# A change to a kernel

A Trainium2 kernel in raw Bass. Each change is traced through the code before it is run; then its result is given, and at the end why.

## The inputs

From the reference program:

~~~python
D_MODEL = 1024
BATCH = 1
SEQ = 512
DEPTH = 2
DEC_BATCH = 8
DEC_SEQ = 8
PAST_LEN = 4096
PAGE_SIZE = 128
EXPAND = 2
D_MIX = EXPAND * D_MODEL
HEAD_DIM = 64
H_A = D_MIX // (2 * HEAD_DIM)
H_B = D_MIX // (2 * HEAD_DIM)
H_KV_B = 2
R_B = H_B // H_KV_B
A_PATTERNS = ((128, 1), (512, 4), (2048, 16))
A_WINDOW = 2048
CMP_BLOCK = 32
CMP_HIDDEN = 128
SLC_BLOCK = 64
SLC_TOPN = 16
SLC_QBLOCK = 64
WIN_B = 512
WIN_QBLOCK = 128
C_DK = 128
C_DV = 128
H_C = D_MIX // C_DK
C_CHUNK = 64
N_EVEN = (DEPTH + 1) // 2
N_ODD = DEPTH // 2
ALPHA = (2 * DEPTH) ** 0.25
BETA = (8 * DEPTH) ** -0.25
SCALE = HEAD_DIM ** -0.5
LN_EPS = 1e-5
RMS_EPS = 1e-6
NEG = -1e30
FORCE = 1e4
AB_SIZES = (H_A * HEAD_DIM,) * 4 + (H_B * HEAD_DIM,) + (H_KV_B * HEAD_DIM,) * 6 + (H_B * HEAD_DIM, 3 * H_B)
AB_COLS = sum(AB_SIZES)
AB_OFFSETS = tuple(int(o) for o in np.cumsum(AB_SIZES)[:-1])
AB_VALUE_SLOTS = (2, 6, 8, 10)
kernel_name = 'hybrid_dilated_nsa_hgrn2_step'
~~~

The reference program's inputs, by name, type and shape:

~~~text
x_prompt: float32 [1, 512, 1024]
x_sample: float32 [8, 8, 1024]
cache_a_k: float32 [1, 8, 2048, 16, 64]
cache_a_v: float32 [1, 8, 2048, 16, 64]
cache_b_cmp_k: float32 [1, 320, 128, 2, 64]
cache_b_cmp_v: float32 [1, 320, 128, 2, 64]
cache_b_slc_k: float32 [1, 320, 128, 2, 64]
cache_b_slc_v: float32 [1, 320, 128, 2, 64]
cache_b_win_k: float32 [1, 8, 512, 2, 64]
cache_b_win_v: float32 [1, 8, 512, 2, 64]
state_c: float32 [1, 8, 16, 128, 128]
page_table: int32 [8, 32]
w_in_ab: float32 [1, 1024, 6960]
w_out_ab: float32 [1, 2048, 1024]
cmp_pe_k: float32 [1, 32, 64]
cmp_w1_k: float32 [1, 2048, 128]
cmp_w2_k: float32 [1, 128, 64]
cmp_pe_v: float32 [1, 32, 64]
cmp_w1_v: float32 [1, 2048, 128]
cmp_w2_v: float32 [1, 128, 64]
w_in_c: float32 [1, 1024, 8192]
c_norm_g: float32 [1, 2048]
w_out_c: float32 [1, 2048, 1024]
lb_param: float32 [2, 2048]
ln_g: float32 [2, 1024]
ln_b: float32 [2, 1024]
~~~

## The kernel

This version passes the check below. Parts that the changes do not touch are left out, as marked.

~~~python
from contextlib import ExitStack
import numpy as np
import concourse.bass as bass
from concourse import mybir
ALU = mybir.AluOpType
ACT = mybir.ActivationFunctionType
AX_X = mybir.AxisListType.X
F32 = mybir.dt.float32
I32 = mybir.dt.int32
U32 = mybir.dt.uint32
P = 128
D_MODEL = 1024
KD = D_MODEL // P
SEQ = 512
NB = 8
NT = 8
TS = NB * NT
TOK = SEQ + TS
TILES = SEQ // P
HD = 64
HA = 16
HB = 16
# ... lines 23 to 28 left out
CB = 32
# ... lines 30 to 43 left out
KC, VC, KS, VS, KW, VW = 5120, 5248, 5376, 5504, 5632, 5760
GB, GL, AB_COLS = 5888, 6912, 6960
# ... lines 46 to 53 left out
    kept, last = None, None
# ... lines 55 to 62 left out
        Space.last = self
# ... lines 64 to 67 left out
    def sb(self, name, shape, dt=F32):
        return self.stack.enter_context(self.nc.sbuf_tensor(f"{self.tag}_{name}", shape, dt))
    def bank(self, name, shape=(P, 512)):
# ... lines 71 to 76 left out
def turn_tokens(nc, rows, xT, ident, ident_in, page_loads, page_rows, ahead):
    with Space(nc, "t0") as s:
        x = s.sb("x", [P, TILES + 1, D_MODEL])
        turned = [s.bank(f"turned{b}", (P, 4, P)) for b in range(4)]
        x_ready = [s.sem(f"x_ready{m}") for m in range(TILES + 1)]
        turn_done, copied, ident_ready, pages_ready = (s.sem(n) for n in ("turn_done", "copied", "ident_ready", "pages_ready"))
        with nc.Block() as block:
# ... lines 84 to 108 left out
            def _(dve):
# ... lines 110 to 118 left out
                nc.vector.tensor_scalar(idx[:, :], pages[:, :], float(per), rest[:, 0:1], ALU.mult, ALU.add).then_inc(copied, 1)
                dve.wait_ge(copied, 2 * len(rows) + 1)
AB_UNITS = ([("b", KC, 408, 0, 0), ("b", KC + 408, 360, 0, 1)] + [("k", KA + 512 * i, 512, 0, i) for i in range(2)]
# ... lines 122 to 126 left out
    kind, c0, n, which, i = unit
    if kind in "qg" and which == 1:
# ... lines 129 to 133 left out
def project_ab(nc, xT, main, main_in, w_in, z, qT, gT, kv, kv_b, sgl, cmp_weights, pe_bias, pTc, vd, zs, ident, d, moved):
# ... lines 135 to 149 left out
        kind, c0, n, which, i = AB_UNITS[u]
        if kind in "qg" and which == 1:
# ... lines 152 to 167 left out
    with Space(nc, "pab") as s:
# ... lines 169 to 175 left out
        sc = gT[1][:, 0:2, :].rearrange("p a (b h n) -> p (a b) h n", b=2, h=HB)
# ... lines 177 to 180 left out
        same, diag = s.sb("same", [PBLK, P]), s.sb("diag", [P, HG])
# ... lines 182 to 184 left out
        turned, blocks_read, hid_done, h_ready, hid_read, m_done, kc_ready, vc_ready = (
            s.sem(n) for n in ("turned", "blocks_read", "hid_done", "h_ready", "hid_read", "m_done", "kc_ready", "vc_ready"))
        s_done, v_done, exp_in, exp_out, gate_ready, p_ready, t_done, line_sem = (
            s.sem(n) for n in ("s_done", "v_done", "exp_in", "exp_out", "gate_ready", "p_ready", "t_done", "line"))
        other_in, slot_in = s.sem("other_in"), [s.sem(f"slot_in{u}") for u in range(2)]
        PRODUCTS, ACT_READS, DVE_READS, SUMS = 8, 3, 5, 4
        pe_done, act_read, dve_read, sums, tokens = (s.sem(n) for n in ("pe_done", "act_read", "dve_read", "sums", "tokens"))
# ... lines 192 to 195 left out
        with nc.Block() as block:
# ... lines 197 to 213 left out
            def _(pe):
# ... lines 215 to 257 left out
                def turn_weights():
                    pe.wait_ge(p_ready, 1)
                    for g in range(KVB):
# ... lines 261 to 263 left out
                        last.then_inc(t_done, 1)
# ... lines 265 to 333 left out
            def places(u):
                kind, c0, cols, which, i = AB_UNITS[u]
# ... lines 336 to 344 left out
            def _(act):
                def silu(u):
                    at = 64 * u + KVB * PBLK
                    act.wait_ge(hid_done, u + 1)
                    nc.scalar.copy(pe_bias[u][:, :], bC[2][:, at:at + 1]).then_inc(hid_read, 1)
                    act.wait_ge(hid_read, u + 1)
                    nc.scalar.activation(h[:, u, :], bC[2][:, 64 * u:at], ACT.Silu, bias=pe_bias[u][:, :]).then_inc(h_ready, 1)
                def gates(u):
                    kind, c0, cols, which, i = AB_UNITS[u]
# ... lines 354 to 357 left out
                for u in range(NU):
# ... lines 359 to 364 left out
                    nc.scalar.copy(zs[u % 2][:, 0:n], bZ[:, 0:n]).then_inc(act_read, 1)
                    if u == 11:
                        act.wait_ge(exp_in, 1)
                        nc.scalar.activation(sc[:, :, :, :], sc[:, :, :, :], ACT.Exp).then_inc(exp_out, 1)
# ... lines 369 to 385 left out
            def _(dve):
# ... lines 387 to 399 left out
                def after(u, i):
# ... lines 401 to 442 left out
                    if (u, i) == (11, 4):
                        nc.vector.tensor_tensor(scf, scf, denf.unsqueeze(2).broadcast_to(flat), ALU.mult).then_inc(p_ready, 1)
                    if (u, i) == (12, 3):
                        for g in range(KVB):
                            dve.wait_ge(t_done, g + 1)
# ... lines 448 to 452 left out
                for u in range(NU):
                    (C11, C12, C21, C22), part, scale = places(u)
                    p0, d0 = PRODUCTS * u, DVE_READS * u
                    def add(out, bank, more):
                        nc.vector.scalar_tensor_tensor(out=out, in0=part(bank), scalar=scale, in1=more, op0=ALU.mult, op1=ALU.add).then_inc(dve_read, 1)
# ... lines 458 to 526 left out
class Norm:
# ... lines 528 to 541 left out
    STEPS = 8
    def vector(self, dve, line, m, n, x, acc):
        nc = self.nc
        for half in range(2):
            c = slice(512 * half, 512 * half + 512)
            line(nc.vector.scalar_tensor_tensor(out=self.r[0:n, c], in0=x[0:n, c], scalar=ALPHA,
                                                in1=acc[half][0:n, :], op0=ALU.mult, op1=ALU.add))
            line(nc.vector.bn_stats(self.stats[0:n, half, :], self.r[0:n, c]))
        line(nc.vector.bn_aggr(self.mv[0:n, :], self.stats[0:n, :, :]))
        nc.vector.tensor_scalar(self.rstd[0:n, 0:1], self.mv[0:n, 1:2], LN_EPS, None, ALU.add).then_inc(self.var_ready, 1)
        dve.wait_ge(self.std_ready, m + 1)
        line(nc.vector.reciprocal(self.rstd[0:n, 0:1], self.rstd[0:n, 1:2]))
        line(nc.vector.tensor_scalar(self.r[0:n, :], self.r[0:n, :], self.mv[0:n, 0:1], self.rstd[0:n, 0:1],
                                     ALU.subtract, ALU.mult))
        line(nc.vector.tensor_tensor(self.r[0:n, :], self.r[0:n, :], self.gain[0:n, :], ALU.mult))
    def scalar(self, act, m, n):
        act.wait_ge(self.var_ready, m + 1)
        self.nc.scalar.activation(self.rstd[0:n, 1:2], self.rstd[0:n, 0:1], ACT.Sqrt).then_inc(self.std_ready, 1)
def attend_prompt(nc, qT, gT, kv, kv_b, sgl, pTc, vd, ident, bias_p, out, finish, ahead):
# ... lines 561 to 573 stand in the diff
        bO = [s.bank(f"bO{u}") for u in range(2)]
        bias_in = [s.sem(f"bias_in{u}") for u in range(2)]
        t_done, t_read = ([s.sem(f"{n}{h}") for h in range(2)] for n in ("t_done", "t_read"))
        s_done, s_read, exp_done, den_ready, p_ready, key_ready, pv_done, o_read = (
# ... lines 578 to 603 stand in the diff
                def store(grp):
                    sp.wait_ge(o_read, grp + 1)
                    sp.dma_start(out[grp], gT[grp // 8][:, grp % 8, :]).then_inc(stored, 16)
                for grp in range(16):
                    if grp >= 2:
                        sp.wait_ge(s_read, 8 * (grp - 1 if grp - 2 < 8 else 8 + 2 * (grp - 9)))
                    sp.dma_start(bias[grp % 2][:, :, :], bias_p[grp]).then_inc(bias_in[grp % 2], 16)
                    if grp == 2:
# ... lines 612 to 618 stand in the diff
            @block.tensor
            def _(pe):
# ... lines 621 to 627 stand in the diff
                            pe.wait_ge(s_read, 2 * (i - 2) + h + 1)
# ... lines 629 to 684 stand in the diff
                            act.wait_ge(s_read, 2 * i + h + 1)
                            at = sc[i % RING][h][:, 0:cols]
                            nc.scalar.activation(at, at, ACT.Exp, bias=nmax[:, i % RING, h:h + 1], scale=-1.0,
                                                 accum_out=den[:, i % RING, h:h + 1]).then_inc(exp_done, 1)
                    ku = keys_step(i)
                    if ku is not None:
                        act.wait_ge(t_done[0], keys_place[ku] + 1)
                        if ku >= 2 and ku < 8:
                            act.wait_ge(s_done, 8 * (ku - 1))
# ... lines 694 to 713 stand in the diff
                            if i >= RING:
                                dve.wait_ge(t_done[h], (place[i - RING] if h == 0 else i - RING) + 1)
                            nc.vector.tensor_tensor_reduce(out=sc[i % RING][h][:, 0:cols], in0=bS[i % 2][h][:, 0:cols],
                                                           in1=bias[grp % 2][:, h, SEQ - cols:SEQ], scale=-1.0, scalar=3e38,
# ... lines 718 to 740 stand in the diff
                for i in range(NJ):
                    u, m, cols = job(i)
                    kind, p, grp = UNITS[u]
                    pool.wait_ge(den_ready, i + 1)
                    for h in range(2):
                        at = sc[i % RING][h][:, 0:cols]
                        c = {"A": 0, "S": HB, "W": 2 * HB}[kind] + h * RB + p
                        gate = 1.0 if kind == "A" else sgl[:, m, c:c + 1]
                        nc.gpsimd.tensor_scalar(at, at, rden[:, i % RING, h:h + 1], gate, ALU.mult, ALU.mult).then_inc(p_ready, 1)
                finish(pool)
    def out_stored(sp):
        sp.wait_ge(stored, 16 * 16)
    return out_stored
def merge_ahead(h, w_rows, ahead):
    return ([(ahead[:, k * D_MODEL:(k + 1) * D_MODEL], w_rows[k * P:(k + 1) * P, :]) for k in range(MERGE_W)]
            + [(ahead[:, MERGE_W * D_MODEL + k * SEQ:MERGE_W * D_MODEL + (k + 1) * SEQ], h[k]) for k in range(MERGE_H)])
MERGE_W, MERGE_H = 3, 2
def merge(nc, h, z, o_a, o_cmp, o_slc, o_win, x_prompt, x_sample, w_out, ln_g, ln_b, x1, x1T, ident, arena, ahead_in, rows_stored, loads, next_weights, kept_rows, kept_in):
    n, rows = TS, slice(SEQ, TOK)
    with Space(nc, "mab") as s:
# ... lines 761 to 770 left out
        acc_s, turned = s.bank("acc_s"), [s.bank(f"turned{b}", (P, 4, P)) for b in range(3)]
# ... lines 772 to 777 left out
        ORDER = (0, 1, TILES, 2, 3)
        with nc.Block() as block:
            @block.sync
            def _(sp):
# ... lines 782 to 801 left out
                def keep_rows(i):
                    m = ORDER[i]
# ... lines 804 to 812 left out
            def _(act):
# ... lines 814 to 816 left out
                for b in range(4):
                    act.wait_ge(turn_done, b + 1)
                    nc.scalar.copy(hs[:, 4 * b:4 * b + 4, :], turned[b % 3][:, :, 0:n]).then_inc(turn_copied, 1)
                def turn_in(i):
                    m = ORDER[i]
                    k = P if m < TILES else n
                    for half in range(2):
                        f = 4 + 2 * i + half
                        act.wait_ge(turn_done, f + 1)
                        nc.scalar.copy(x1T[:, 4 * half:4 * half + 4, m * P:m * P + k], turned[f % 3][:, :, 0:k]).then_inc(turn_copied, 1)
# ... lines 827 to 829 left out
                nc.scalar.copy(y2[:, :], acc_s[n:P, :]).then_inc(y2_ready, 1)
# ... lines 831 to 838 left out
            def _(pool):
                pool.wait_ge(sig_ready, 2)
                Line(pool, pool_line)(nc.gpsimd.tensor_tensor(sig[:, 0, :], sig[:, 0, :], ins[:, 0, :], ALU.mult))
                nc.gpsimd.tensor_tensor(ins[:, 2, :], ins[:, 2, :], sig[:, 0, :], ALU.mult).then_inc(ha_ready, 1)
            @block.vector
            def _(dve):
# ... lines 845 to 852 left out
                nc.vector.tensor_tensor(ins[:, 1, :].rearrange("p (r g d) -> p g r d", g=KVB, d=HD),
                                        ins[:, 3, :].rearrange("p (g r d) -> p g r d", g=KVB, d=HD),
                                        sig[:, 1, :].rearrange("p (g r d) -> p g r d", g=KVB, d=HD), ALU.mult).then_inc(hb_ready, 1)
# ... lines 856 to 867 left out
            def _(pe):
                def place(f):
# ... lines 870 to 880 left out
                def turn(i):
                    m = ORDER[i]
                    k = P if m < TILES else n
                    pe.wait_ge(normed, i + 1)
                    for half in range(2):
                        bank = place(4 + 2 * i + half)
                        for j in range(4):
                            c = (4 * half + j) * P
                            last = nc.tensor.transpose(bank[:, j, 0:k], x1[0:k, m, c:c + P], ident[0:k, 0:k])
                        last.then_inc(turn_done, 1)
# ... lines 891 to 931 left out
def attend_sample_a(nc, z, cache_k, cache_v, o, on, ident, consts, arena, ring_in, new_in_ring, next_rows, idx, spare_in):
    NP, NF, NK, RING = HA // 2, 5, 10, 13
    KEYS = NK * P + NT
    QUAD = 4 * NT
    (kc, kl), (vc, vl) = cache_parts(cache_k), cache_parts(cache_v)
    with Space(nc, "sa") as s:
# ... lines 938 to 945 left out
        sc = [s.sb(f"sc{u}", [P, KEYS]) for u in range(2)]
        pT, pT_new = s.sb("pT", [P, NK, P]), s.sb("pT_new", [NT, P])
        bias, own = s.sb("bias", [P, KEYS]), s.sb("own", [P, 4, HD])
        nmax3, nmax, den, rden = s.sb("nmax3", [P, 3]), s.sb("nmax", [P, 1]), s.sb("den", [P, 1]), s.sb("rden", [P, 1])
        wide = s.sb("wide", [P, 4, HD])
        bT = [s.bank(f"bT{w}") for w in range(4)]
        bS = [s.bank(f"bS{i}") for i in range(3)]
        bO = s.bank("bO")
        slot_in = ring_in + [s.sem(f"slot_in{i}") for i in range(NF, RING)]
        new_in, copied = ([s.sem(f"{n}{u}") for u in range(2)] for n in ("new_in", "copied"))
        stored = [s.pool_dma_sem(f"stored{u}") for u in range(2)]
        bias_ready, zeroed, turned, scored, s_read, max_ready, exp_done = (
            s.sem(n) for n in ("bias_ready", "zeroed", "turned", "scored", "s_read", "max_ready", "exp_done"))
        den_ready, weighed, o_read, wide_ready, on_ready = (s.sem(n) for n in ("den_ready", "weighed", "o_read", "wide_ready", "on_ready"))
# ... lines 960 to 962 left out
        place = {part: at for at, part in enumerate(parts)}
# ... lines 964 to 975 left out
        with nc.Block() as block:
            @block.sync
            def _(sp):
                def load(at):
# ... lines 980 to 986 left out
                    if f < 4:
                        sp.dma_start(slot[:, :, :], big[b, :, 2 * f:2 * f + 2, :]).then_inc(slot_in[at % RING], 16)
                    else:
                        sp.dma_start(slot[:, :, :].rearrange("p r c -> p (r c)"), last[b, 96:128, 1, :, :]).then_inc(slot_in[at % RING], 16)
# ... lines 991 to 994 left out
                sp.dma_start(own[:, :, :].rearrange("p h d -> p (h d)"), consts["own_head"]).then_inc(bias_ready, 16)
# ... lines 996 to 1018 left out
            def _(pe):
# ... lines 1020 to 1023 left out
                def keys(b, f):
                    at = place[b, f]
                    pe.wait_ge(slot_in[at % RING], 16 * (at // RING) + 16)
# ... lines 1027 to 1034 left out
                def scores(b, f):
                    for e in range(2):
                        pe.wait_ge(copied[e], copies(key_fill(b, f, 3), e))
                    if b >= 1 and f % 2 == 0:
                        pe.wait_ge(s_read, 3 * (b - 1) + f // 2 + 1)
                    for half in range(2):
                        for c in range(4):
                            j, rows = 2 * c + half, slice(QUAD * c, QUAD * (c + 1))
                            last = nc.tensor.matmul(bS[f // 2][rows, 2 * P * (f % 2):2 * P * (f % 2 + 1)], q_own[:, b, j, :],
                                                    kT[(NF * b + f) % 3][:, j, :], start=(half == 0), stop=(half == 1))
                    if f == NF - 1:
                        for half in range(2):
                            for c in range(4):
                                j, rows = 2 * c + half, slice(QUAD * c, QUAD * (c + 1))
                                last = nc.tensor.matmul(bS[2][rows, 2 * P:2 * P + NT], q_own[:, b, j, :],
                                                        kT_new[:, j, b * NT:(b + 1) * NT], start=(half == 0), stop=(half == 1))
                    last.then_inc(scored, 1)
                def turn_weights(b):
                    pe.wait_ge(exp_done, b + 1)
# ... lines 1054 to 1060 left out
                def weigh(b):
                    for e in range(2):
                        pe.wait_ge(copied[e], copies(weight_fill(b, 2), e))
                    pe.wait_ge(new_in[b % 2], 16 * (b // 2) + 16)
                    if b >= 1:
                        pe.wait_ge(o_read, b)
                    for c in range(4):
                        rows, cols = slice(QUAD * c, QUAD * (c + 1)), slice(4 * HD * c, 4 * HD * (c + 1))
                        nc.tensor.matmul(bO[rows, 0:4 * HD], pT_new[:, rows], v_new[b % 2][:, cols], start=True, stop=False)
                    for f in range(NF):
                        at = place[b, NF + f]
                        pe.wait_ge(slot_in[at % RING], 16 * (at // RING) + 16)
                        for t in range(2):
                            for c in range(4):
                                rows, cols = slice(QUAD * c, QUAD * (c + 1)), slice(4 * HD * c, 4 * HD * (c + 1))
                                last = nc.tensor.matmul(bO[rows, 0:4 * HD], pT[:, 2 * f + t, rows], ring[at % RING][:, t, cols],
                                                        start=False, stop=(f == NF - 1 and t == 1))
                        last.then_inc(weighed, 1)
# ... lines 1079 to 1095 left out
            def copy_key(eng, copy, e, b, f):
                for i in range(4):
                    n = key_fill(b, f, i)
                    if n % 2 == e:
# ... lines 1100 to 1102 left out
                        copy(kT[(NF * b + f) % 3][:, 2 * i:2 * i + 2, :].rearrange("p j k -> p (j k)"), bT[n % 4][:, :]).then_inc(copied[e], 1)
# ... lines 1104 to 1116 left out
            def _(act):
                act.wait_ge(turned, 1)
                nc.scalar.copy(kT_new[:, :, :].rearrange("p j t -> p (j t)"), bT[0][:, :]).then_inc(copied[0], 1)
                for b in range(NB + 1):
                    for f in range(NF):
                        if b < NB:
                            copy_key(act, nc.scalar.copy, 0, b, f)
                        if f == 1 and b >= 1:
                            act.wait_ge(max_ready, b)
                            nc.scalar.activation(sc[(b - 1) % 2][:, :], sc[(b - 1) % 2][:, :], ACT.Exp, bias=nmax[:, :], scale=-1.0,
                                                 accum_out=den[:, :]).then_inc(exp_done, 1)
# ... lines 1128 to 1130 left out
            def _(dve):
# ... lines 1132 to 1138 left out
                def outputs(b):
                    dve.wait_ge(exp_done, b + 1)
# ... lines 1141 to 1143 left out
                    nc.vector.scalar_tensor_tensor(out=wide[:, :, :], in0=bO[:, 0:4 * HD].rearrange("p (h d) -> p h d", d=HD),
                                                   scalar=rden[:, :], in1=own[:, :, :], op0=ALU.mult, op1=ALU.mult).then_inc(o_read, 1)
                    dve.wait_ge(o_read, b + 1)
# ... lines 1147 to 1160 left out
                for b in range(NB + 1):
                    for f in range(NF):
# ... lines 1163 to 1168 left out
                        if f == 0 and b >= 1:
                            add_bias(b - 1, 2)
                            dve.wait_ge(s_read, 3 * b)
                            if b >= 2:
                                dve.wait_ge(exp_done, b - 1)
# ... lines 1174 to 1182 left out
def compress_sample(nc, z, pools, idx, weights, pe_bias, x, x_in, kc, vc, next_rows, first, first_in, qd, kT_new, loads, ident):
    NCHUNK, NU, FILLS = CB * HD // P, 2 * NB, 8
    ON_ACT = (2, 4, 6)
    pool_rows = [p.rearrange("e n (s c) g d -> (e n s) (c g d)", c=CB) for p in pools]
    with Space(nc, "cmp") as s:
# ... lines 1188 to 1194 left out
        bT, bH, bM = [s.bank(f"bT{u}") for u in range(4)], [s.bank(f"bH{u}") for u in range(2)], [s.bank(f"bM{u}") for u in range(2)]
        w_in, grouped, copied = ([s.sem(f"{n}{u}") for u in range(2)] for n in ("w_in", "grouped", "copied"))
        turned, h_done, h_ready, m_done, m_read = (s.sem(n) for n in ("turned", "h_done", "h_ready", "m_done", "m_read"))
# ... lines 1198 to 1204 left out
        with nc.Block() as block:
# ... lines 1206 to 1220 left out
            def _(pool):
                def gather(i):
                    b, u = divmod(i, 2)
                    pool.indirect_dma_start(x[u][:, :, :].rearrange("p c k -> p (c k)"), None, pool_rows[u],
                                            bass.IndirectOffsetOnAxis(ap=idx[:, b:b + 1], axis=0)).then_inc(x_in[u], 16)
# ... lines 1226 to 1295 left out
            def turn_in(engine, copy, i, f):
# ... lines 1297 to 1300 left out
                copy(xT[i % 2][:, 2 * f:2 * f + 2, :, :].rearrange("p k g n -> p (k g n)"), bT[f % 4][:, :]).then_inc(copied[e], 1)
# ... lines 1302 to 1347 left out
def attend_sample_b(nc, z, pools, idx, win_k, win_v, first, first_in, second, kc, vc, qd, kT_new, consts, const_ready, o_cmp, o_slc, o_win, ident, ahead):
    NKT, TC, GONE = CB, 8, -2e4
    NOLD = NKT * P
    pool_rows = [p.rearrange("e n (s c) g d -> (e n s) (c g d)", c=CB) for p in pools]
    wk, wv = (c.rearrange("e b (p c) g d -> (e b) p c (g d)", c=4) for c in (win_k, win_v))
    with Space(nc, "sb") as s:
        xk, xv = ([x, y] for x, y in zip(first, second))
# ... lines 1355 to 1357 left out
        sc, sc_w, pc = s.sb("sc", [P, NOLD + NT]), s.sb("sc_w", [P, 4 * P + NT]), s.sb("pc", [P, P])
        pT = [s.sb(f"pT{u}", [P, 4, P]) for u in range(4)]
# ... lines 1360 to 1369 left out
        bT, bS = [s.bank(f"bT{u}") for u in range(3)], [s.bank(f"bS{u}") for u in range(3)]
        bM, bO = s.bank("bM"), s.bank("bO")
        w_in, copied = ([s.sem(f"{n}{u}") for u in range(2)] for n in ("w_in", "copied"))
        stored = [s.pool_dma_sem(f"stored{u}") for u in range(2)]
        xk_in, xv_in = ([sem, s.pool_dma_sem(n)] for sem, n in zip(first_in, ("xk1_in", "xv1_in")))
        turned, scored, s_read, weighed, o_done, o_read = (
            s.sem(n) for n in ("turned", "scored", "s_read", "weighed", "o_done", "o_read"))
        c_done, cmax_ready, c_exp, pc_ready, g_done, sel_read, ad_ready, bd_ready = (
            s.sem(n) for n in ("c_done", "cmax_ready", "c_exp", "pc_ready", "g_done", "sel_read", "ad_ready", "bd_ready"))
        max_ready, exp_done, line_sem = (s.sem(n) for n in ("max_ready", "exp_done", "line"))
        fills = []
        for b in range(-1, NB + 1):
            mine, before, after = 0 <= b < NB, b >= 1, b + 1 < NB
            for kind, j in (("K", 0), ("K", 1), ("K", 2), ("P", 0), ("K", 3), ("P", 1), ("K", 4), ("P", 2), ("K", 5), ("Pc", 0),
                            ("P", 3), ("K", 6), ("P", 4), ("K", 7), ("P", 5), ("W", 0), ("P", 6), ("P", 7), ("Pw", 0), ("Pn", 0)):
                if kind in "KW" and mine:
                    fills.append((kind, b, j, int(kind == "K" and j in (0, 1, 2, 3, 5, 7))))
# ... lines 1387 to 1390 left out
        number = {f[:3]: n for n, f in enumerate(fills)}
        engine = [f[3] for f in fills]
# ... lines 1393 to 1397 left out
        with nc.Block() as block:
            @block.sync
            def _(sp):
                def load(b):
# ... lines 1402 to 1406 left out
                    for j, c in enumerate((VS, VW)):
                        sp.dma_start(v_new[u][:, j, :], z[SEQ + b * NT:SEQ + (b + 1) * NT, c:c + P]).then_inc(w_in[u], 16)
                def store(b):
                    sp.wait_ge(o_read, b + 1)
                    for j, dst in enumerate((o_cmp, o_slc, o_win)):
                        sp.dma_start(dst[SEQ + b * NT:SEQ + (b + 1) * NT, :].rearrange("t (h d) -> h t d", d=HD),
                                     ob[b % 2][:, j, :]).then_inc(stored[b % 2], 16)
                for b in range(NB):
                    load(b)
                    if b == 1:
                        s.clear_last(sp)
                    if b >= 2:
                        store(b - 2)
                ahead(sp)
                for b in (NB - 2, NB - 1):
                    store(b)
            @block.gpsimd
            def _(pool):
                def gather(b, x, rows, ready):
                    pool.indirect_dma_start(x[b % 2][:, :, :].rearrange("p c k -> p (c k)"), None, rows,
                                            bass.IndirectOffsetOnAxis(ap=idx[:, b:b + 1], axis=0)).then_inc(ready[b % 2], 16)
# ... lines 1428 to 1447 stand in the diff
            def _(pe):
                def begin(n):
                    if n >= 3:
                        e, count = copies(n - 3)
                        pe.wait_ge(copied[e], count)
                    return bT[n % 3]
                def wait_copy(*fill):
                    e, count = copies(number[fill])
                    pe.wait_ge(copied[e], count)
                def own(b):
                    return qd[:, b, :, :, :].rearrange("p g r t -> p (g r t)")
                def blocks(b):
                    if b >= 1:
                        pe.wait_ge(sel_read, b)
                    nc.tensor.matmul(bM[:, 0:P], own(b), kc[:, b, :], start=True, stop=True).then_inc(c_done, 1)
                def groups(b):
                    pe.wait_ge(pc_ready, b + 1)
                    nc.tensor.matmul(bM[:, P:2 * P], group[:, :], pc[:, :], start=True, stop=True).then_inc(g_done, 1)
                    bank = begin(number["Pc", b, 0])
                    nc.tensor.transpose(bank[:, 0:P], pc[:, :], ident[:, :]).then_inc(turned, 1)
                def keys(b, j):
                    if j == 0:
                        pe.wait_ge(xk_in[b % 2], 16 * (b // 2) + 16)
                    bank = begin(number["K", b, j])
                    for t in range(4):
                        last = nc.tensor.transpose(bank[:, t * P:(t + 1) * P], xk[b % 2][:, 4 * j + t, :], ident[:, :])
                    last.then_inc(turned, 1)
                def window_keys(b):
                    pe.wait_ge(w_in[b % 2], 64 * (b // 2) + 64)
                    bank = begin(number["W", b, 0])
# ... lines 1478 to 1480 left out
                def scores(b, j):
                    n = score_no(b, j)
                    if n >= 3:
                        pe.wait_ge(s_read, n - 2)
                    bank = bS[n % 3]
                    if j == "n":
                        for i in range(2):
                            last = nc.tensor.matmul(bank[:, i * NT:(i + 1) * NT], own(b), kT_new[:, i, b * NT:(b + 1) * NT], start=True, stop=True)
                    elif j == "w":
                        wait_copy("W", b, 0)
                        last = nc.tensor.matmul(bank[:, :], own(b), kT_w[:, :], start=True, stop=True)
                    else:
                        wait_copy("K", b, j)
                        last = nc.tensor.matmul(bank[:, :], own(b), kT[:, 512 * j:512 * (j + 1)], start=True, stop=True)
                    last.then_inc(scored, 1)
                def turn(b, j):
                    pe.wait_ge(exp_done, 5 * b + j // 2 + 1)
                    bank = begin(number["P", b, j])
                    for t in range(4):
                        last = nc.tensor.transpose(bank[:, t * P:(t + 1) * P], sc[:, (4 * j + t) * P:(4 * j + t + 1) * P], ident[:, :])
                    last.then_inc(turned, 1)
                def turn_window(b):
                    pe.wait_ge(exp_done, 5 * b + 5)
                    bank = begin(number["Pw", b, 0])
# ... lines 1505 to 1507 left out
                def turn_new(b):
                    bank = begin(number["Pn", b, 0])
                    nc.tensor.transpose(bank[0:NT, 0:P], sc[:, NOLD:NOLD + NT], ident[:, :])
                    nc.tensor.transpose(bank[0:NT, P:2 * P], sc_w[:, 4 * P:4 * P + NT], ident[:, :]).then_inc(turned, 1)
                def weigh(b, j):
                    if j == 0:
                        pe.wait_ge(xv_in[b % 2], 16 * (b // 2) + 16)
                        if b >= 1:
                            pe.wait_ge(o_read, b)
                    wait_copy("P", b, j)
                    for t in range(4):
                        for g in range(KVB):
                            r = slice(HD * g, HD * g + HD)
                            last = nc.tensor.matmul(bO[r, HD:2 * HD], pT[j % 4][:, t, r], xv[b % 2][:, 4 * j + t, r],
                                                    start=(j == 0 and t == 0), stop=False)
                    last.then_inc(weighed, 1)
                def weigh_rest(b):
# ... lines 1525 to 1527 left out
                    for g in range(KVB):
                        r = slice(HD * g, HD * g + HD)
                        nc.tensor.matmul(bO[r, HD:2 * HD], pT_n[:, 0, r], v_new[b % 2][:, 0, r], start=False, stop=True)
                    for t in range(4):
                        for g in range(KVB):
                            r = slice(HD * g, HD * g + HD)
                            nc.tensor.matmul(bO[r, 2 * HD:3 * HD], pT_w[:, t, r], xwv[b % 2][:, t, r], start=(t == 0), stop=False)
                    for g in range(KVB):
                        r = slice(HD * g, HD * g + HD)
# ... lines 1537 to 1572 left out
            def _(act):
                def copy(dst, *fill, rows=P, cols=4 * P):
                    n = number[fill]
                    act.wait_ge(turned, n + 1)
                    nc.scalar.copy(dst, bT[n % 3][0:rows, 0:cols]).then_inc(copied[0], 1)
# ... lines 1578 to 1585 left out
                def exp(b, i):
                    c = slice(1024 * i, 1024 * i + 1024 + (NT if i == 3 else 0))
                    nc.scalar.activation(sc[:, c], sc[:, c], ACT.Exp, bias=nmax[:, 0:1], scale=-1.0, accum_out=den4[:, b % 2, i:i + 1]).then_inc(exp_done, 1)
                for b in range(-1, NB + 1):
# ... lines 1590 to 1593 left out
                    if before:
                        act.wait_ge(max_ready, b)
                        if b >= 3:
                            act.wait_ge(o_read, b - 2)
# ... lines 1598 to 1613 left out
                    if before:
                        nc.scalar.activation(sc_w[:, :], sc_w[:, :], ACT.Exp, bias=nmax[:, 1:2], scale=-1.0, accum_out=den[:, (b - 1) % 2, 2:3]).then_inc(exp_done, 1)
# ... lines 1616 to 1629 left out
            def _(dve):
# ... lines 1631 to 1637 left out
                def copy_keys(b, j):
# ... lines 1639 to 1642 left out
                    nc.vector.tensor_copy(kT[:, 512 * j:512 * (j + 1)], bT[n % 3][:, :]).then_inc(copied[1], 1)
# ... lines 1644 to 1646 left out
                def block_weights(b):
# ... lines 1648 to 1650 left out
                    nc.vector.scalar_tensor_tensor(out=pc[:, :], in0=pc[:, :], scalar=TINY, in1=pc[:, :],
                                                   op0=ALU.is_ge, op1=ALU.mult).then_inc(pc_ready, 1)
# ... lines 1653 to 1666 left out
                def add_bias(b, j):
# ... lines 1668 to 1673 left out
                    if b >= 1:
                        dve.wait_ge(turned, number[{"w": ("Pw", b - 1, 0), "n": ("Pn", b - 1, 0)}.get(j, ("P", b - 1, j))] + 1)
# ... lines 1676 to 1684 left out
                def outputs(b):
                    dve.wait_ge(exp_done, 5 * b + 5)
# ... lines 1687 to 1691 left out
                    nc.vector.tensor_tensor(ob[b % 2][:, :, :], bO[:, 0:3 * HD].rearrange("p (j d) -> p j d", d=HD),
                                            rden[:, :].unsqueeze(2).broadcast_to([P, 3, HD]), ALU.mult).then_inc(o_read, 1)
# ... lines 1694 to 1727 left out
def recurrence(nc, xT, w_in, consts, const_ready, state0, state_p, state_s, oT, ident, moves, arena, ahead_in, next_weights, next_rows, next_in, bR, spare, spare_free):
# ... lines 1729 to 1732 left out
    with Space(nc, "rec") as s:
# ... lines 1734 to 1762 left out
        bS, bA, bU, bO, bX = (s.bank(n) for n in ("bS", "bA", "bU", "bO", "bX"))
# ... lines 1764 to 1781 left out
        turned, own_turned, pairs_done = (s.sem(n) for n in ("turned", "own_turned", "pairs_done"))
# ... lines 1783 to 1791 left out
        with nc.Block() as block:
# ... lines 1793 to 1827 left out
            def _(pe):
# ... lines 1829 to 1971 left out
                def own_state(h, b):
                    own = nc.tensor.matmul(bS[:, b * NT:(b + 1) * NT], st0[h % 2][:, b, :], q_in[h % 2][:, SEQ + b * NT:SEQ + (b + 1) * NT],
                                           start=False, stop=True, skip_group_check=True)
                    if b == NB - 1:
                        own.then_inc(os_done, 1)
# ... lines 1977 to 2021 left out
            def _(act):
# ... lines 2023 to 2030 left out
                def copy(h, n, to):
                    act.wait_ge(product_done, PRODUCTS * h + (1, 3, 9, 11)[n])
                    nc.scalar.copy(to, bR[0][:, 0:SEQ // 2]).then_inc(copied, 1)
                for h in range(HC + 1):
# ... lines 2035 to 2037 left out
                    if before:
# ... lines 2039 to 2041 left out
                        nc.scalar.copy(rows[h % 2][:, :], bS[:, 0:2 * P]).then_inc(rows_ready, 1)
                    if behind:
# ... lines 2044 to 2046 left out
                        nc.scalar.copy(v[:, :, :].rearrange("p m v -> p (m v)"), bO[:, :]).then_inc(v_read, 1)
# ... lines 2048 to 2120 left out
            def _(dve):
# ... lines 2122 to 2220 left out
                def far_exponents(h):
                    if h >= 1:
                        dve.wait_ge(pairs_done, h)
                    for i, width in enumerate(LEVELS):
                        half = width // 2
                        c, f = split(cum[:, 0:SEQ], width), split(far[:, i, :], width)
                        turn = c[:, :, half - 1:half].broadcast_to([P, SEQ // width, half])
# ... lines 2228 to 2317 left out
def project_out(nc, oT, w_out, x1, kept_rows, ln_g, ln_b, y_rows, ahead, begun, all_stored):
    AHEAD = len(ahead)
    n = TS
    with Space(nc, "out") as s:
# ... lines 2322 to 2329 left out
        ORDER = (0, 1, TILES, 2, 3)
# ... lines 2331 to 2410 left out
def build(nc, d):
    with ExitStack() as top:
        Space.kept, Space.last = top, None
# ... lines 2414 to 2419 left out
        ident = keep(top, "ident", [P, P])
# ... lines 2421 to 2423 left out
        per = PAGE // CB
# ... lines 2425 to 2430 left out
        with ExitStack() as s:
            hT = [keep(s, f"gT{i}", [P, 8, SEQ]) for i in range(2)]
            kv = [a[:, :].rearrange("p (m c) -> p m c", m=TILES) for a in arena[0:2]]
            qT = [arena[2][:, :].rearrange("p (g t) -> p g t", g=8), keep(s, "qT1", [P, 8, SEQ])]
            kv_b = keep(s, "kv_b", [P, TILES, GB - KC + 3 * HB])
# ... lines 2436 to 2469 left out
            first_in, sb_const_ready = [sem(f"first_{n}_in") for n in "kv"], sem("sb_const_ready")
# ... lines 2471 to 2551 left out
def pair_masks():
    s, t = np.arange(P)[:, None], np.arange(P)[None, :]
    own = (s // NT == t // NT) & (s <= t)
# ... lines 2555 to 2571 left out
~~~

## The check

Each version is built for the chip and then run in the instruction-level simulator with its race detector on. The run must end, and the outputs must be finite and agree with the reference within bounds. A version can fail by a data race, a semaphore race, a deadlock, NaN or inf, wrong values, a read of memory that it has not written, or a refusal by the build. The simulator fills memory that was never written with NaN and refuses most reads of bytes that still belong to an earlier tile.

## Change 1, to the kernel above

~~~diff
--- before.py
+++ after.py
@@ -561,13 +561,14 @@
     UNITS = [("A", p, p) for p in range(8)] + [(kind, r, 8 + r) for r in range(RB) for kind in "SW"]
     NU, NJ = len(UNITS), TILES * len(UNITS)
     KEYS_OF = {u for u, (kind, p, grp) in enumerate(UNITS) if kind == "A" or p == 0}
-    LAG, RING, AHEAD = 4, 5, 1
+    LAG, RING, TURNED, BEHIND = 3, 4, 4, 5
+    ORDER = (1, 3, 0, 2)
     with Space(nc, "ap") as s:
         bias = [s.sb(f"bias{u}", [P, 2, SEQ]) for u in range(2)]
         kT_a = [s.sb(f"kTa{u}", [P, SEQ]) for u in range(2)]
         kT_b = {"S": s.sb("kTs", [P, SEQ]), "W": s.sb("kTw", [P, SEQ])}
         sc = [[s.sb(f"sc{u}{h}", [P, SEQ]) for h in range(2)] for u in range(RING)]
-        pT = [[s.sb(f"pT{u}{h}", [P, TILES, SEQ]) for h in range(2)] for u in range(2)]
+        pT = [[s.sb(f"pT{u}{h}", [P, SEQ]) for h in range(2)] for u in range(TURNED)]
         nmax, den, rden = (s.sb(n, [P, RING, 2]) for n in ("nmax", "den", "rden"))
         bS = [[s.bank(f"bS{u}{h}") for h in range(2)] for u in range(2)]
         bT = [s.bank(f"bT{h}") for h in range(2)]
@@ -578,26 +579,24 @@
             s.sem(n) for n in ("s_done", "s_read", "exp_done", "den_ready", "p_ready", "key_ready", "pv_done", "o_read"))
         stored = s.pool_dma_sem("stored")
         place, keys_place, n_keys = {}, {}, {}
-        turn = 0
+        n_turned = 0
         for i in range(-4, NJ + LAG):
+            if 0 <= i - LAG < NJ:
+                place[i - LAG] = n_turned
+                n_turned += 1
             if i % TILES == 0 and i // TILES + 1 in KEYS_OF:
-                keys_place[i // TILES + 1] = turn
+                keys_place[i // TILES + 1] = n_turned
                 n_keys[i // TILES + 1] = len(n_keys) + 1
-                turn += 1
-            if 0 <= i - LAG < NJ:
-                place[i - LAG] = turn
-                turn += 1
+                n_turned += 1
         def job(i):
-            u, m = divmod(i, TILES)
+            u, m = i // TILES, ORDER[i % TILES]
             return u, m, (m + 1) * P
         def keys_of(u):
             kind, p, grp = UNITS[u]
             return kT_a[p % 2] if kind == "A" else kT_b[kind]
         def keys_step(i):
             return i // TILES + 1 if i % TILES == 0 and i // TILES + 1 in KEYS_OF else None
-        def done_unit(i):
-            return (i - LAG - 1) // TILES if 0 <= i - LAG - 1 < NJ and (i - LAG - 1) % TILES == TILES - 1 else None
-        STEPS = range(-4, NJ + LAG + 2)
+        STEPS = range(-4, NJ + BEHIND + 1)
         with nc.Block() as block:
             @block.sync
             def _(sp):
@@ -612,7 +611,7 @@
                         s.clear_last(sp)
                     if grp >= 4:
                         store(grp - 4)
-                sp.wait_ge(pv_done, 8)
+                sp.wait_ge(pv_done, TILES * 8)
                 ahead(sp)
                 for grp in range(12, 16):
                     store(grp)
@@ -621,7 +620,7 @@
                 def scores(i):
                     u, m, cols = job(i)
                     kind, p, grp = UNITS[u]
-                    if m == 0 and u in KEYS_OF:
+                    if i % TILES == 0 and u in KEYS_OF:
                         pe.wait_ge(key_ready, n_keys[u])
                     for h in range(2):
                         if i >= 2:
@@ -629,56 +628,74 @@
                         r = slice(HD * h, HD * h + HD)
                         nc.tensor.matmul(bS[i % 2][h][:, 0:cols], qT[0 if kind == "A" else 1][r, p, m * P:(m + 1) * P],
                                          keys_of(u)[r, 0:cols], start=True, stop=True).then_inc(s_done, 1)
-                for i in STEPS:
-                    if 0 <= i + AHEAD < NJ:
-                        scores(i + AHEAD)
-                    ku = keys_step(i)
-                    if ku is not None:
-                        kind, p, grp = UNITS[ku]
-                        if keys_place[ku]:
-                            pe.wait_ge(t_read[0], keys_place[ku])
-                        for m in range(TILES):
-                            if kind == "A":
-                                own = kv[0][:, m, p * P:(p + 1) * P]
-                            else:
-                                c = {"S": KS - KC, "W": KW - KC}[kind]
-                                own = kv_b[:, m, c:c + P]
-                            last = nc.tensor.transpose(bT[0][:, m * P:(m + 1) * P], own, ident[:, :])
-                        last.then_inc(t_done[0], 1)
-                    if 0 <= i - LAG < NJ:
-                        u, m, cols = job(i - LAG)
-                        for h in range(2):
-                            pe.wait_ge(p_ready, 2 * (i - LAG) + h + 1)
-                            at = place[i - LAG] if h == 0 else i - LAG
-                            if at:
-                                pe.wait_ge(t_read[h], at)
-                            for j in range(m + 1):
-                                last = nc.tensor.transpose(bT[h][:, j * P:(j + 1) * P], sc[(i - LAG) % RING][h][:, j * P:(j + 1) * P], ident[:, :])
-                            last.then_inc(t_done[h], 1)
-                    u = done_unit(i)
-                    if u is not None:
-                        kind, p, grp = UNITS[u]
-                        pe.wait_ge(t_read[0], place[TILES * u + 3] + 1)
-                        pe.wait_ge(t_read[1], TILES * u + 4)
-                        out = bO[grp % 2]
+                def turn(i):
+                    u, m, cols = job(i)
+                    pe.wait_ge(p_ready, 2 * i + 2)
+                    if place[i]:
+                        pe.wait_ge(t_read[0], place[i])
+                    if i:
+                        pe.wait_ge(t_read[1], i)
+                    for j in range(m + 1):
+                        for h, half in ((0, 0), (1, 1), (0, 1), (1, 0)):
+                            r = slice(HD * half, HD * half + HD)
+                            last = nc.tensor.transpose(bT[h][:, j * P + HD * half:j * P + HD * half + HD],
+                                                       sc[i % RING][h][r, j * P:(j + 1) * P], ident[r, r])
+                            if j == m and half == 1 - h:
+                                last.then_inc(t_done[h], 1)
+                def turn_keys(u):
+                    kind, p, grp = UNITS[u]
+                    if keys_place[u]:
+                        pe.wait_ge(t_read[0], keys_place[u])
+                    for m in range(TILES):
+                        if kind == "A":
+                            own = kv[0][:, m, p * P:(p + 1) * P]
+                        else:
+                            c = {"S": KS - KC, "W": KW - KC}[kind]
+                            own = kv_b[:, m, c:c + P]
+                        last = nc.tensor.transpose(bT[0][:, m * P:(m + 1) * P], own, ident[:, :])
+                    last.then_inc(t_done[0], 1)
+                def weigh(i):
+                    u, m, cols = job(i)
+                    kind, p, grp = UNITS[u]
+                    pe.wait_ge(t_read[0], place[i] + 1)
+                    pe.wait_ge(t_read[1], i + 1)
+                    out = bO[grp % 2]
+                    if i % TILES == 0:
                         if kind != "W" and grp >= 2:
                             pe.wait_ge(o_read, grp - 1)
                         if kind == "S":
                             for h in range(2):
                                 nc.tensor.matmul(out[HD * h:HD * h + HD, :], vd[:, h, p, :], pTc[h][:, :], start=True, stop=False)
-                        for j in range(TILES):
-                            for h in range(2):
-                                if kind == "A":
-                                    own = kv[1][:, j, p * P + HD * h:p * P + HD * h + HD]
-                                else:
-                                    c = {"S": VS - KC, "W": VW - KC}[kind] + HD * h
-                                    own = kv_b[:, j, c:c + HD]
-                                last = nc.tensor.matmul(out[HD * h:HD * h + HD, j * P:], own, pT[u % 2][h][:, j, j * P:],
-                                                        start=(kind == "A" and j == 0), stop=(kind != "S" and j == TILES - 1))
-                        last.then_inc(pv_done, 1)
+                    for j in range(m + 1):
+                        for h in range(2):
+                            if kind == "A":
+                                own = kv[1][:, j, p * P + HD * h:p * P + HD * h + HD]
+                            else:
+                                c = {"S": VS - KC, "W": VW - KC}[kind] + HD * h
+                                own = kv_b[:, j, c:c + HD]
+                            last = nc.tensor.matmul(out[HD * h:HD * h + HD, m * P:(m + 1) * P], own, pT[i % TURNED][h][:, j * P:(j + 1) * P],
+                                                    start=(kind == "A" and j == 0), stop=(kind != "S" and j == m))
+                    last.then_inc(pv_done, 1)
+                for i in STEPS:
+                    if 0 <= i - LAG < NJ:
+                        turn(i - LAG)
+                    if 0 <= i + 1 < NJ:
+                        scores(i + 1)
+                    ku = keys_step(i)
+                    if ku is not None:
+                        turn_keys(ku)
+                    if 0 <= i - BEHIND < NJ:
+                        weigh(i - BEHIND)
             @block.scalar
             def _(act):
                 for i in STEPS:
+                    if 0 <= i - LAG < NJ:
+                        j = i - LAG
+                        u, m, cols = job(j)
+                        act.wait_ge(t_done[0], place[j] + 1)
+                        if j >= TURNED:
+                            act.wait_ge(pv_done, j - TURNED + 1)
+                        nc.scalar.copy(pT[j % TURNED][0][:, 0:cols], bT[0][:, 0:cols]).then_inc(t_read[0], 1)
                     if 0 <= i < NJ:
                         u, m, cols = job(i)
                         for h in range(2):
@@ -694,20 +711,13 @@
                         nc.scalar.copy(keys_of(ku)[:, :], bT[0][:, :]).then_inc(t_read[0], 1)
                         act.wait_ge(t_read[0], keys_place[ku] + 1)
                         act.sem_inc(key_ready, 1)
-                    if 0 <= i - LAG < NJ:
-                        u, m, cols = job(i - LAG)
-                        act.wait_ge(t_done[0], place[i - LAG] + 1)
-                        if u >= 2:
-                            act.wait_ge(pv_done, u - 1)
-                        nc.scalar.copy(pT[u % 2][0][:, 0:m + 1, m * P:(m + 1) * P],
-                                       bT[0][:, 0:cols].rearrange("p (j q) -> p j q", q=P)).then_inc(t_read[0], 1)
             @block.vector
             def _(dve):
                 for i in STEPS:
                     if 0 <= i < NJ:
                         u, m, cols = job(i)
                         kind, p, grp = UNITS[u]
-                        if m == 0 and kind != "W":
+                        if i % TILES == 0 and kind != "W":
                             dve.wait_ge(bias_in[grp % 2], 16 * (grp // 2) + 16)
                         for h in range(2):
                             dve.wait_ge(s_done, 2 * i + h + 1)
@@ -718,23 +728,24 @@
                                                            op0=ALU.add, op1=ALU.min,
                                                            accum_out=nmax[:, i % RING, h:h + 1]).then_inc(s_read, 1)
                     if 0 <= i - 1 < NJ:
-                        dve.wait_ge(exp_done, 2 * (i - 1) + 2)
+                        dve.wait_ge(exp_done, 2 * i)
                         if i - 1 >= RING:
                             dve.wait_ge(p_ready, 2 * (i - 1 - RING) + 2)
                         nc.vector.reciprocal(rden[:, (i - 1) % RING, :], den[:, (i - 1) % RING, :]).then_inc(den_ready, 1)
                     if 0 <= i - LAG < NJ:
-                        u, m, cols = job(i - LAG)
-                        dve.wait_ge(t_done[1], i - LAG + 1)
-                        if u >= 2:
-                            dve.wait_ge(pv_done, u - 1)
-                        nc.vector.tensor_copy(pT[u % 2][1][:, 0:m + 1, m * P:(m + 1) * P],
-                                              bT[1][:, 0:cols].rearrange("p (j q) -> p j q", q=P)).then_inc(t_read[1], 1)
-                    u = done_unit(i - 1)
-                    if u is not None and UNITS[u][0] != "S":
+                        j = i - LAG
+                        u, m, cols = job(j)
+                        dve.wait_ge(t_done[1], j + 1)
+                        if j >= TURNED:
+                            dve.wait_ge(pv_done, j - TURNED + 1)
+                        nc.vector.tensor_copy(pT[j % TURNED][1][:, 0:cols], bT[1][:, 0:cols]).then_inc(t_read[1], 1)
+                    if 0 <= i - BEHIND - 1 < NJ and (i - BEHIND - 1) % TILES == TILES - 1:
+                        u = (i - BEHIND - 1) // TILES
                         kind, p, grp = UNITS[u]
-                        dve.wait_ge(pv_done, u + 1)
-                        g = gT[0 if kind == "A" else 1][:, p, :]
-                        nc.vector.tensor_tensor(g, bO[grp % 2][:, :], g, ALU.mult).then_inc(o_read, 1)
+                        if kind != "S":
+                            dve.wait_ge(pv_done, TILES * u + TILES)
+                            g = gT[0 if kind == "A" else 1][:, p, :]
+                            nc.vector.tensor_tensor(g, bO[grp % 2][:, :], g, ALU.mult).then_inc(o_read, 1)
                 dve.wait_ge(o_read, 16)
             @block.gpsimd
             def _(pool):
@@ -1428,20 +1439,16 @@
                 pool.wait_ge(w_in[0], 64)
                 for x, rows, ready in ((xk, pool_rows[0], xk_in), (xv, pool_rows[1], xv_in)):
                     gather(1, x, rows, ready)
-                def distances(b):
+                for b in range(NB):
                     pool.wait_ge(ad_ready, b + 1)
                     if b >= 2:
                         pool.wait_ge(s_read, score_no(b - 2, 7) + 1)
                     for j in range(TC):
                         nc.gpsimd.tensor_tensor(bd[b % 2][:, 4 * j:4 * j + 4, :], ad[:, :].unsqueeze(1).broadcast_to([P, 4, P]),
                                                 slope_c[:, 4 * j:4 * j + 4].unsqueeze(2).broadcast_to([P, 4, P]), ALU.add).then_inc(bd_ready, 1)
-                distances(0)
-                for b in range(NB - 1):
-                    distances(b + 1)
-                    if b + 2 < NB:
-                        pool.wait_ge(turned, number["K", b, 7] + 1)
-                        gather(b + 2, xk, pool_rows[0], xk_in)
-                    if b >= 1:
+                    if b >= 1 and b + 1 < NB:
+                        pool.wait_ge(turned, number["K", b - 1, 7] + 1)
+                        gather(b + 1, xk, pool_rows[0], xk_in)
                         pool.wait_ge(weighed, TC * b)
                         gather(b + 1, xv, pool_rows[1], xv_in)
             @block.tensor
~~~

### Trace

1. Hunks in order.
 - Constants: LAG 3, RING 4, TURNED 4, BEHIND 5, ORDER (1,3,0,2). `sc` has four slots, and `pT` becomes eight tiles [P, SEQ].
 - `place`/`keys_place`: the turn is numbered before the keys, `job` maps m through ORDER, and STEPS ends at NJ+BEHIND.
 - sync: `ahead` waits for `pv_done` 32 instead of 8.
 - PE: `scores` tests `i % TILES`; `turn` uses 64-row transposes into `bT[0]`, `bT[1]`; `weigh` runs per job into `bO`, with one `pv_done` per job.
 - ACT and DVE: copies move, and pT-slot waits become `pv_done` j-3.
 - DVE: the `exp_done` constant is rewritten, and outputs wait for `pv_done` 4u+4.
 - `attend_sample_b`, gpsimd: distances and gathers are reordered in one loop.

2. Space. `pT` was 2·2·4·512·4 = 32 KiB per partition and is now 4·2·2 KiB = 16 KiB. `sc` goes from 20 to 16 KiB. The total shrinks.

3. Numbering of `bT[0]`. Does `place` agree with both engines? In the table loop, step i gives turn i-3 its number first, then the keys. PE runs `turn(i - LAG)`, `scores(i + 1)`, `turn_keys(ku)`; ACT copies job i-3, does exp, then copies keys. Step -4 gives keys 0 number 0, step 0 gives keys 1 number 1, step 3 gives job 0 number 2, and step 4 gives job 1 number 3 and keys 2 number 4. ACT increments `t_read[0]` in the same order, so `t_read[0] >= place[i]` means every earlier fill was read. `bT[1]` has jobs only, and `t_read[1] >= i` matches.

4. Transposes by halves. Input `sc[..][r, j*P:(j+1)*P]` is 64 partitions by 128 columns; the identity block `ident[r, r]` starts on the same partitions. The output is 128 partitions by 64 columns at j·128+64·half. Both halves fill the 128 columns, so the result equals the whole transpose. The first-matmul flag clears bits and not data, so the second half keeps the first.

5. Can two row tiles write one bank at once? The Trainium skill's PSUM page forbids that for different row tiles. The sequence (h, half) is (0,0), (1,1), (0,1), (1,0): row tile 0 to bank 0, row tile 64 to bank 1, row tile 64 to bank 0, row tile 0 to bank 1. The third needs the row group held by the second, and the Trainium skill's TensorE page says matmuls start and end in program order, so the first has ended when the second has. The fourth issues behind the third, on the first's row group; its bank-1 predecessor, the second, shares the third's row group and is over before the third runs. For the next j, (0,0) uses row tile 0 behind (1,0), which follows (0,1), the last writer of bank 0. Its (1,1) follows that (0,0), hence comes after (1,0). The alternation keeps neighbours in different banks and separates same-bank row tiles. How strictly a checker treats this is not shown.

6. Increments: `j == m and half == 1 - h` picks the third transpose for h=0 and the fourth for h=1, each the last into its bank and the last read of `sc[..][h]`. In-order completion covers the others.

7. `sc` ring, slot i%4. DVE at job 4 writes `sc[0][h]` after `t_done[0]` reaches place[0]+1 = 3, and `t_done[1]` reaches 1. PE's turn(0) is at step 3, before DVE's step 4 needs it. For job 30 the wait is on job 26, turned at step 29. `nmax` and `den` use the same ring: turn(i-4) waits `p_ready`, which follows `den_ready` and `exp_done` for that job, so old readers are over. `rden` keeps its own wait, `p_ready` of i-1-RING.

8. The `exp_done` value: 2·(i-1)+2 is 2·i. Nothing changes; the reciprocal of job i-1 still sees both exps.

9. `pT` slots. Job 4 reuses slot 0 after `pv_done >= 1`, that is weigh(0), issued at PE step 5. ACT copies job 4 at step 7. For the middle job 20 it is `pv_done` 17, weigh(16), step 21, and the copy is at step 23. `weigh(i)` waits `t_read[0] >= place[i]+1` and `t_read[1] >= i+1`, so both halves are written. Columns 0:(m+1)·128 are copied, and weigh reads j up to m: no stale column is read.

10. Cycle of waits? PE step i: turn(i-3) needs DVE step i-2 and Pool; scores(i+1) needs `s_read` of job i-1, DVE step i-1; weigh(i-5) needs copies of step i-2. DVE step i needs scores from PE step i-1, turn(i-3) from PE step i, and for outputs weigh(i-6), PE step i-1. ACT step i needs PE step i, and DVE step i for the exp; DVE reaches its step-i `tensor_tensor_reduce` before its own step-i copy. Every edge points to an earlier step or earlier place in the step. Keys at step 4(ku-1) wait for `s_done` 8(ku-1), jobs up to i-1, which are issued. The last step NJ+5 gives DVE job NJ-1. No cycle among these.

11. Accumulation in `bO`. For kind A, each (h, m) starts at j=0 and stops at j=m. m=1 fills columns 128:256, then m=3's start clears bits over the bank's quadrants; the m=1 sum is complete, so lost bits cost nothing. For S, the `pTc` matmul with start covers all 512 columns at `i % TILES == 0`, before S's first m=1. S and W then add with start False, bits set. The total equals the older sum.

12. One doubt about flags: for W, m=1 ends with stop True, and m=3 then continues with start False in the same bank. The hardware ignores `last_mm`. `skip_group_check=True` occurs in `own_state`, where column slices of start False also stop, which suggests a group check; here the argument is absent. Its rule is not shown. The older code stopped only on columns 384:512 while reading all, so the check is not a strict per-column one. This stays a risk and not a finding.

13. `bO` reuse: grp 2 waits `o_read` 1, set after `pv_done >= 4` and the DVE multiply of grp 0. For S of grp 8, `o_read` 7 covers grp 6. The outputs wait 4u+4 counts all four jobs of u; W's includes S's.

14. `sp.wait_ge(pv_done, TILES * 8)` is 32: the A units, jobs 0 to 31, are weighed, and their scores and key turns come before that. So `kv` and `qT[0]` have been read.

15. gpsimd in `attend_sample_b`. Old order: d0, d1, xk2, d2, xk3, xv2. New: d0, d1, xk2, xv2, d2, xk3, xv3. b runs 1 to 6, gathering 2 to 7 into both. `turned` of K(b-1,7) frees xk slot (b+1)%2, and `weighed` 8b frees xv's. Can d(b+1) now be held by something that needs it? It waits behind weigh(b-1), whose probabilities turn in fill round b together with K(b); d(b+1) feeds scores of b+1, a later round. The printed fill order shows no return edge, though the driver loops are left out.

16. Weighing: buffers, counters and sums close. The riskiest access is the half transposes into `bT`, closed by `for h, half in ((0, 0), (1, 1), (0, 1), (1, 0))` with in-order completion. The residual risk is the W stop flags under an unseen group check, leading to a refusal. The forecast is a pass.

Verdict before the run: it passes the check (chance of passing: 70 in 100).

### Result

The version failed with a data race.

~~~text
PsumBankConflict: PSUM bank conflict (core 0): PE WRITE(ap_bT0) and the earlier PE WRITE(ap_bT0) both use PSUM bank 4, partitions 0-31, and nothing orders them: the earlier instruction is PE instruction #1277 and engine PE is only synchronized with PE instructions through #1272. PSUM collision: two Tensor Engine matmuls from different row tiles (stationary operands at SBUF partitions 0 and 64, tiling mode 64x128) write the same PSUM bank quadrant (partitions 0-127 and 0-127) without ordering. The PE array runs different row tiles of one tiling mode concurrently; on trn2 this is NRT error 1004 (PSUM_COLLISION) at 4 or more fp32 columns per matmul and silently wrong sums at 1-2 columns.
Prior Instruction I-2836 :  PE Matmult wait:S[ap_t_read0]>=2 out=[dt.float32@ap_bT0_set:[[512, 128], [1, 64]]] in=[dt.float32@ident_set:[[128, 64], [1, 64]], dt.float32@ap_sc00_set:[[512, 64], [1, 128]]] start_tensor_calc=True stop_tensor_calc=True is_transpose=True tile_size=(64, 128) tile_position=(0, 0) 
Current Instruction I-2838 :  PE Matmult out=[dt.float32@ap_bT0_set+64:[[512, 128], [1, 64]]] in=[dt.float32@ident_set+8256:[[128, 64], [1, 64]], dt.float32@ap_sc00_set+32768:[[512, 64], [1, 128]]] start_tensor_calc=True stop_tensor_calc=True is_transpose=True tile_size=(64, 128) tile_position=(64, 0) 
~~~

## Trying a fix

Both writes belong to `turn(0)`, where `place[0]` is 2. I-2836 is pair (0, 0): row tile 0, `ap_bT0` from column 0. I-2838 is pair (0, 1): identity offset 8256 = 64*128+64, `sc` offset 32768 = 64*512, so row tile 64, same bank at +64. Between them comes only (1, 1) into `bT[1]`. No semaphore lies there: PE is synchronized through #1272, the earlier write is #1277. Step 5 took queue order for completion, but different row tiles run concurrently. The added `for h, half` loop sets this off, for `bT[1]` too. A repair needs one row tile per bank. All eight banks are taken, so whole 128-row transposes serve. Separately, step 12's W stop is moved to the unit's last job, a precaution.

~~~diff
--- before.py
+++ after.py
@@ -637,9 +637,8 @@
                         pe.wait_ge(t_read[1], i)
                     for j in range(m + 1):
-                        for h, half in ((0, 0), (1, 1), (0, 1), (1, 0)):
-                            r = slice(HD * half, HD * half + HD)
-                            last = nc.tensor.transpose(bT[h][:, j * P + HD * half:j * P + HD * half + HD],
-                                                       sc[i % RING][h][r, j * P:(j + 1) * P], ident[r, r])
-                            if j == m and half == 1 - h:
+                        for h in range(2):
+                            last = nc.tensor.transpose(bT[h][:, j * P:(j + 1) * P],
+                                                       sc[i % RING][h][:, j * P:(j + 1) * P], ident[:, :])
+                            if j == m:
                                 last.then_inc(t_done[h], 1)
                 def turn_keys(u):
@@ -675,5 +674,6 @@
                                 own = kv_b[:, j, c:c + HD]
                             last = nc.tensor.matmul(out[HD * h:HD * h + HD, m * P:(m + 1) * P], own, pT[i % TURNED][h][:, j * P:(j + 1) * P],
-                                                    start=(kind == "A" and j == 0), stop=(kind != "S" and j == m))
+                                                    start=(kind == "A" and j == 0),
+                                                    stop=(j == m and (kind == "A" or (kind == "W" and i % TILES == TILES - 1))))
                     last.then_inc(pv_done, 1)
                 for i in STEPS:
~~~

Every transpose into `bT[0]` or `bT[1]` now uses all 128 rows, as `turn_keys` does, so no second row tile meets a bank. Each `t_done[h]` still rises once per job, on the last transpose into its bank, and no space changes. The score matmuls keep one row tile per `bS` bank. The W group stays open until its last job. What remains is a fault hidden behind the first, in the per-job sums or the reordered gathers; a pass is likelier. Chance of passing: 83 in 100.

The patched version passed the check.

The run confirms that whole-height transposes with one row tile remove the conflict; the patched version was not run on a chip. The patch cures the fault but gives up the 64-row halves and any overlap between them. "A repair needs one row tile per bank" is too strong: a semaphore wait between different row tiles would also order them. The precautionary `stop` hunk was not tested alone, so its need is unproven.

## Why change 1 failed

The rule is in the message and on the Trainium skill's PSUM page: different row tiles may not write one bank at once, and software must order them. Before the change each transpose into `bT[h]` took all 128 rows of `sc`, so no second row tile met a bank.

A chip would be exposed too. The skill reports error 1004 from 4 fp32 columns, and these writes have 64. This exact spacing was not run on a chip.

The trace in hindsight. Step 5 looked at the right pair and closed it wrongly. It said: "the first has ended when the second has". In-order start and end is what the TensorE page states. What was assumed is that the third starts only after the second has ended. Sharing a row group does not give that: the same page says one matmul's drain overlaps the next one's fill, and that matmuls on different row groups start about 4 ns apart. So the first can still be draining into `bT[0]` when the third begins. The fourth against the second in `bT[1]` rests on the same assumption, and so do the step's claims for the next j and its summary that the alternation separates same-bank row tiles.

Step 16 then took that order as the closing line. Step 12's stop-flag worry was not what the message reported. The failed version was built and reached the simulator, so the build did not refuse the earlier flags. That run ended in `turn(0)`, before any W sum, and the patched version stops W only on its last job, so no run shows whether the simulator would have objected to them. The counts in steps 3 and 7 hold.

To carry over. When a change splits a TensorE operation into row tiles, list the row tiles of one tiling mode that write each PSUM bank quadrant, and demand a wait or an explicit drain between different ones or a separate bank or quadrant for each; in-order start and end alone does not keep them apart.
